# A change to a kernel

A Trainium2 kernel in Tile for eight cores. Each change is traced through the code before it is run; then its result is given, and at the end why.

## The inputs

From the reference program:

~~~python
D_MODEL = 2048
BATCH = 1
SEQ = 256
DEPTH = 1
CONV_CH = D_MODEL // 2
CONV_K = 31
HEAD_DIM = 128
HEADS_PER_GROUP = 4
DILATED_GROUPS = ((128, 1), (512, 4), (2048, 16))
N_GROUPS = len(DILATED_GROUPS)
N_ATTN_HEADS = HEADS_PER_GROUP * N_GROUPS
ATTN_WIDTH = N_ATTN_HEADS * HEAD_DIM
ATTN_OUT_WIDTH = HEADS_PER_GROUP * HEAD_DIM
BAND_BLOCK = 128
OFF_Q = 2 * CONV_CH
OFF_K = OFF_Q + ATTN_WIDTH
OFF_V = OFF_K + ATTN_WIDTH
OFF_G = OFF_V + ATTN_WIDTH
IN_COLS = OFF_G + 2 * D_MODEL
PEER_HEADS = 8
PEER_NKEYS = 128
PEER_EXPERTS = PEER_NKEYS * PEER_NKEYS
PEER_TOPK = 16
PEER_QDIM = 256
PEER_HALF = PEER_QDIM // 2
PEER_CHUNK = 128
EPS = 1e-6
kernel_name = "hybrid_conv_dilatedattn_peer_adaln"
_drawn_inputs = setup_float32
def setup_float32(seed: int = 0) -> dict:
    key = jax.random.key(0)
    ks = jax.random.split(key, 24)
    D, L = D_MODEL, DEPTH
    nrm = lambda k, shape, s: jax.random.normal(k, shape, jnp.float32) * s
    return {
        "x": nrm(ks[0], (BATCH, SEQ, D), 1.0),
        "c": nrm(ks[1], (BATCH, D), 1.0),
        "norm1_g": 1.0 + nrm(ks[2], (L, D), 0.02),
        "norm2_g": 1.0 + nrm(ks[3], (L, D), 0.02),
        "w_ada": nrm(ks[4], (L, D, 6 * D), 0.5 * D ** -0.5),
        "b_ada": nrm(ks[5], (L, 6 * D), 0.01),
        "w_in": nrm(ks[6], (L, D, IN_COLS), D ** -0.5),
        "conv_dw": nrm(ks[7], (L, CONV_K, CONV_CH), CONV_K ** -0.5),
        "conv_db": nrm(ks[8], (L, CONV_CH), 0.01),
        "conv_ln_g": 1.0 + nrm(ks[9], (L, CONV_CH), 0.02),
        "conv_ln_b": nrm(ks[10], (L, CONV_CH), 0.01),
        "w_conv_out": nrm(ks[11], (L, CONV_CH, D), CONV_CH ** -0.5),
        "b_conv_out": nrm(ks[12], (L, D), 0.01),
        "q_norm_g": 1.0 + nrm(ks[13], (L, N_ATTN_HEADS, HEAD_DIM), 0.02),
        "k_norm_g": 1.0 + nrm(ks[14], (L, N_ATTN_HEADS, HEAD_DIM), 0.02),
        "w_attn_o": nrm(ks[15], (L, ATTN_OUT_WIDTH, D), ATTN_OUT_WIDTH ** -0.5),
        "w_out": nrm(ks[16], (L, D, D), D ** -0.5),
        "peer_w_q": nrm(ks[17], (L, D, PEER_HEADS * PEER_QDIM), D ** -0.5),
        "peer_sub_keys": nrm(ks[18], (L, PEER_HEADS, 2, PEER_NKEYS, PEER_HALF), PEER_HALF ** -0.5),
        "peer_w_up": nrm(ks[19], (L, PEER_EXPERTS, D), D ** -0.5),
        "peer_w_down": nrm(ks[20], (L, PEER_EXPERTS, D), PEER_HEADS ** -0.5),
    }
def setup_float32(seed=0):
    import zlib
    import numpy as np
    out = dict(_drawn_inputs(seed))
    spreads = {}
    factors = {'norm1_g': 8.0,
     'norm2_g': 22.509,
     'b_ada': 6.273,
     'conv_db': 35.296,
     'conv_ln_g': 25.219,
     'conv_ln_b': 52.955,
     'b_conv_out': 37.258,
     'q_norm_g': 8.0,
     'k_norm_g': 8.0}
    for name, (base, spread) in spreads.items():
        noise = np.random.default_rng([zlib.crc32(name.encode()), seed]).standard_normal(out[name].shape)
        drawn = base * np.exp(spread * noise) if base else spread * noise
        out[name] = __import__('jax').numpy.asarray(drawn.astype(out[name].dtype))
    for name, factor in factors.items():
        out[name] = (out[name] * factor).astype(out[name].dtype)
    return out
def setup_inputs():
    return {k: jnp.asarray(v).astype(jnp.bfloat16) for k, v in setup_float32(0).items()}
~~~

## The kernel

This version passes the check below. Parts that the changes do not touch are left out, as marked.

~~~python
import contextlib
import concourse.bass as bass
from concourse import mybir
from concourse.masks import make_identity
G8 = [list(range(8))]
E8 = ("core_a", "core_b", "hbm")
F32 = mybir.dt.float32
F16 = mybir.dt.float16
BF = mybir.dt.bfloat16
I32 = mybir.dt.int32
U32 = mybir.dt.uint32
A = mybir.ActivationFunctionType
O = mybir.AluOpType
AX = mybir.AxisListType
EPS = 1e-6
DEPTH = 4
OFF_Q, OFF_K, OFF_V, OFF_G = 2048, 3584, 5120, 6656
def input_shard_spec():
    return {
        "norm2_g": (None, E8),
        "conv_dw": (None, None, E8),
        "conv_db": (None, E8),
# ... lines 23 to 32 left out
    }
def exchange(tc, items):
    with tc.collective(replica_groups=G8, shared_outs=[it[0] for it in items], sems=len(items)) as cc:
        incs = []
        for sem, (o, i, kind, pat) in zip(cc.sems, items):
            incs.append(cc.remote_dma_broadcast_einops(o, i, remote_sem=sem, **{kind: pat}))
        return [cc.wait_inc(sem, inc, acquire=[it[0]]) for sem, inc, it in zip(cc.sems, incs, items)]
def kernel(tc, ins, outs):
    nc = tc.nc
    ET = mybir.EngineType
    with tc.manual_schedule(engines={ET.PE, ET.DVE, ET.Activation, ET.SP}):
        _body(tc, ins, outs)
def _body(tc, ins, outs):
    nc = tc.nc
    V, S, P, T = nc.vector, nc.scalar, nc.gpsimd, nc.tensor
    flight, holds = [], []
    def behind(i, other, why):
        tc.add_manual_dep(i.ins, other.ins.name, mybir.DependencyInfo(mybir.DependencyClass.Sync, mybir.DependencyReason.DATA), reason=why)
    depth = [DEPTH]
    def load(out, in_):
        i = nc.sync.dma_start(out=out, in_=in_)
        if len(flight) >= depth[0]:
            behind(i, flight[-depth[0]], "load depth")
        while holds:
            behind(i, holds.pop(), "exchange first")
        flight.append(i)
    def rsqrt(o, x_, tmp, n):
        V.tensor_single_scalar(tmp[:, 0:n].bitcast(I32), x_.bitcast(I32), 1, op=O.arith_shift_right)
        V.tensor_scalar(o.bitcast(I32), tmp[:, 0:n].bitcast(I32), -1.0, 1597463007.0, op0=O.mult, op1=O.add)
        for _ in range(2):
            V.tensor_tensor(tmp[:, 0:n], o, o, op=O.mult)
            V.scalar_tensor_tensor(tmp[:, 0:n], tmp[:, 0:n], -0.5, x_, op0=O.mult, op1=O.mult)
            V.scalar_tensor_tensor(o, tmp[:, 0:n], 1.5, o, op0=O.add, op1=O.mult)
    out = outs[0]
    with contextlib.ExitStack() as es:
        cst = es.enter_context(tc.sbuf_pool(name="cst", bufs=1))
        big = es.enter_context(tc.sbuf_pool(name="big", bufs=1))
        upp = es.enter_context(tc.sbuf_pool(name="upp", bufs=1))
        act = es.enter_context(tc.sbuf_pool(name="act", bufs=1))
        sm = es.enter_context(tc.sbuf_pool(name="sm", bufs=1))
        ps = es.enter_context(tc.psum_pool(name="ps", bufs=1))
        K = 1024
        def pa(name, bufs=4):
            return ps.tile([128, 512], F32, name=name, tag="a", bufs=bufs)
        def ptr(name, dt=F16):
            return ps.tile([128, 1024], dt, name=name, tag="t", bufs=2)
        def pss(name, shape=(128, 512), dt=F32):
            return ps.tile(list(shape), dt, name=name, tag="s", bufs=2)
        cT = cst.tile([128, 16], BF, name="cT")
        nc.sync.dma_start(out=cT[:], in_=ins["c"][0].rearrange("(p j) -> p j", p=128))
        vecB = cst.tile([34, 128], BF, name="vecB")
# ... lines 84 to 88 left out
        x = act.tile([128, 2, 2048], BF, name="x", offset=0)
        wada = ins["w_ada"][0].rearrange("(p j) n -> p j n", p=128)
        ada = [upp.tile([128, 16, 256], BF, name=f"ada{c}", offset=c * 8 * K) for c in range(5)]
        def load_ada(c):
            for h in range(4):
                load(ada[c][:, h * 4:h * 4 + 4], wada[:, h * 4:h * 4 + 4, bass.ds(pid * 256 + c * 2048, 256)])
        for a_ in range(2):
# ... lines 96 to 99 left out
        vecA = cst.tile([16, 128], BF, name="vecA")
        sdma(out=vecA[:], in_=ins["norm1_g"][0].rearrange("(j p) -> j p", p=128))
        bad = cst.tile([6, 256], BF, name="bad")
# ... lines 103 to 108 left out
        win = ins["w_in"][0].rearrange("(k p) n -> p k n", p=128)
        def load_w(dst, col, w=256, step=4):
            for h in range(0, 16, step):
                load(dst[:, h:h + step], win[:, h:h + step, bass.ds(col, w)])
        wg = big.tile([128, 2, 16, 128], BF, name="wg", offset=0)
        wqk = big.tile([128, 16, 512], BF, name="wqk", offset=8 * K)
        wv = big.tile([128, 16, 256], BF, name="wv", offset=24 * K)
        wgt = big.tile([128, 2, 16, 256], BF, name="wgt", offset=32 * K)
# ... lines 117 to 121 left out
        vecC = cst.tile([8, 128], BF, name="vecC")
# ... lines 123 to 126 left out
        skey = sm.tile([128, 2, 128], BF, name="skey")
# ... lines 128 to 131 left out
        wao = big.tile([128, 4, 256], BF, name="wao", offset=60 * K)
        load(wao[:], ins["w_attn_o"][0].rearrange("(r p) n -> p r n", p=128))
        wco = big.tile([128, 8, 256], BF, name="wco", offset=56 * K)
        for h in range(2):
            load(wco[:, h * 4:h * 4 + 4], ins["w_conv_out"][0].rearrange("(r p) n -> p r n", p=128)[:, h * 4:h * 4 + 4])
        xo = sm.tile([128, 2, 256], BF, name="xo")
# ... lines 138 to 141 left out
        id32 = cst.tile([128, 128], F32, name="id32")
        make_identity(nc, id32[:])
        iota = cst.tile([128, 128], F16, name="iota")
        P.iota(iota[:], pattern=[[1, 128]], base=0, channel_multiplier=0, allow_small_or_imprecise_dtypes=True)
        dist = act.tile([128, 512], I32, name="dist", offset=24 * K)
        P.iota(dist[:].rearrange("p (a b) -> p a b", a=2), pattern=[[128, 2], [-1, 256]], base=0, channel_multiplier=1)
        id16 = cst.tile([128, 128], F16, name="id16")
        V.tensor_copy(id16[:], id32[:])
        idb = cst.tile([128, 128], BF, name="idb")
        V.tensor_copy(idb[:], id32[:])
        ones = cst.tile([128, 128], F32, name="ones")
        V.memset(ones[:], 1.0)
        wrm = cst.tile([128, 512], BF, name="wrm")
        V.memset(wrm[:], 0.5)
        def warm(n):
            pw = pa("pw")
            for _ in range(n):
                T.matmul(pw[:], idb[:], wrm[:], start=True, stop=True)
        u = sm.tile([128, 286], F16, name="u")
        V.memset(u[:, 0:30], 0.0)
        th = sm.tile([128, 16], F32, name="th")
        S.activation(th[:], cT[:], A.Tanh, scale=0.5)
        sc_ = sm.tile([128, 16], F32, name="sc_")
        V.scalar_tensor_tensor(sc_[:], th[:], 1.0, cT[:], op0=O.add, op1=O.mult)
        sil = cst.tile([128, 16, 2], F16, name="sil")
        V.tensor_scalar(sil[:, :, 0], sc_[:], 0.5, None, op0=O.mult)
        V.scalar_tensor_tensor(sil[:, :, 1], sc_[:], 0.5, sil[:, :, 0], op0=O.mult, op1=O.subtract)
        xss = sm.tile([128, 2, 2], F32, name="xss")
        xn = act.tile([128, 2, 2048], F16, name="xn", offset=8 * K)
        xsc = act.tile([128, 2, 1024], F32, name="xsc", offset=16 * K)
        for a_ in range(2):
# ... lines 173 to 175 left out
        xr = sm.tile([128, 2], F32, name="xr")
        xs1 = sm.tile([128, 2], F32, name="xs1")
        rtmp = sm.tile([128, 8], F32, name="rtmp")
# ... lines 179 to 181 left out
        for a_ in range(2):
# ... lines 183 to 185 left out
        for ct in range(2):
            T.transpose(vpa[:, 64 + 6 * ct:70 + 6 * ct], bad[:, ct * 128:(ct + 1) * 128], idb[0:6, 0:6])
        vTA = cst.tile([128, 28], F32, name="vTA")
# ... lines 189 to 192 left out
        mod = cst.tile([128, 6, 2], F32, name="mod")
        def gemv(chs, name):
            n = len(chs)
            gp = pss(name)
            for i, c in enumerate(chs):
                for j in range(16):
                    for ct in range(2):
                        T.matmul(gp[:, (i * 2 + ct) * 2:(i * 2 + ct) * 2 + 2], ada[c][:, j, ct * 128:(ct + 1) * 128],
                                 sil[:, j, :], start=(i == 0 and j == 0 and ct == 0), stop=(j == 15), skip_group_check=True)
            gv = gp[:, 0:4 * n].rearrange("p (c t) -> p c t", t=2)
            c0 = chs[0]
            mv = mod[:, c0:c0 + n, :].rearrange("p a b -> p (a b)")
            V.tensor_copy(mv, gv[:, :, 0])
            V.tensor_tensor(mv, mv, gv[:, :, 1], op=O.add)
            V.tensor_tensor(mod[:, c0:c0 + n, :], mod[:, c0:c0 + n, :], bada[:, c0:c0 + n, :], op=O.add)
# ... lines 208 to 210 left out
        vT = cst.tile([128, 42], F32, name="vT")
        V.tensor_copy(vT[:, 0:34], vps[:, 0:34])
        lnh = cst.tile([128, 2], F32, name="lnh")
        V.tensor_scalar(lnh[:], vT[:, 32:34], 0.5, None, op0=O.mult)
        dg = upp.tile([128, 31, 128], BF, name="dg", offset=48 * K)
        def taps(k0, k1):
            for k in range(k0, k1):
                V.tensor_scalar(dg[:, k, :], idb[:], vT[:, k:k + 1], 0.5, op0=O.mult, op1=O.mult)
        taps(0, 12)
        xT = []
        for q in range(4):
            pt = ps.tile([128, 4, 256], F16, name=f"xT{q}", tag="a", bufs=4)
# ... lines 223 to 226 left out
        m1r = sm.tile([128, 8, 4], F32, name="m1r")
        exchange(tc, [(m1r[:], mod[:, 0:2, :].rearrange("p a b -> p (a b)"), "repeat", "R p f -> S p R f")])
        a1 = sm.tile([128, 16], F32, name="a1")
# ... lines 230 to 232 left out
        hT = act.tile([128, 16, 256], F16, name="hT", offset=16 * K)
# ... lines 234 to 240 left out
        qss = sm.tile([128, 2, 4], F32, name="qss")
        qn = upp.tile([128, 2, 512], F16, name="qn", offset=56 * K)
        vv = sm.tile([128, 2, 256], F16, name="vv")
        sq_ = sm.tile([128, 2, 128], F32, name="sq_")
        qr = sm.tile([128, 2, 4], F32, name="qr")
        pqk = [pa("pqk0"), None]
        def qk(a_, n0, n1):
            for n in range(n0, n1):
                k = korder[n]
                T.matmul(pqk[a_][:], hT[:, k, a_ * 128:(a_ + 1) * 128], wqk[:, k, :], start=(n == 0), stop=(n == 15))
        def qksq(a_):
            for i in range(4):
                S.activation(sq_[:, i % 2, :], pqk[a_][:, i * 128:(i + 1) * 128], A.Square, accum_out=qss[:, a_, i:i + 1])
# ... lines 254 to 259 left out
        msk = act.tile([128, 3, 512], F32, name="msk", offset=26 * K)
        dtmp = act.tile([128, 512], I32, name="dtmp", offset=32 * K)
# ... lines 262 to 267 left out
        bias = upp.tile([128, 2, 256], F32, name="bias", offset=62 * K)
# ... lines 269 to 283 left out
        tg = sm.tile([128, 256], F32, name="tg")
# ... lines 285 to 288 left out
        qkg = cst.tile([128, 2], F32, name="qkg")
        V.scalar_tensor_tensor(qkg[:], vT[:, 38:40], 128.0 ** -0.5, vT[:, 40:42], op0=O.mult, op1=O.mult)
        qkT = act.tile([128, 4, 256], F16, name="qkT", offset=32 * K)
        ptq = [ptr("ptq0"), ptr("ptq1")]
        for a_ in range(2):
# ... lines 294 to 299 left out
        md = sm.tile([128, 8], F32, name="md")
        mdv = md[:].rearrange("p (a j t) -> p a j t", a=2, j=2)
        nm = sm.tile([128, 4], F32, name="nm")
        sb_ = act.tile([128, 4, 256], F32, name="sb_", offset=28 * K)
        pr = upp.tile([128, 4, 256], F16, name="pr", offset=58 * K)
        prT = upp.tile([128, 4, 256], F16, name="prT", offset=60 * K)
        def score(ix):
            a_, j = ix // 2, ix % 2
            p_ = pss(f"psc{ix}")
            T.matmul(p_[:, 0:256], qkT[:, j, a_ * 128:(a_ + 1) * 128], qkT[:, 2 + j, :], start=True, stop=True)
            V.tensor_tensor(sb_[:, ix, :], p_[:, 0:256], bias[:, a_, :], op=O.add)
            V.reduce_max(mdv[:, a_, j, 0:1], sb_[:, ix, :], axis=AX.X)
            V.tensor_scalar(nm[:, ix:ix + 1], mdv[:, a_, j, 0:1], -1.0, None, op0=O.mult)
            S.activation(pr[:, ix, :], sb_[:, ix, :], A.Exp, bias=nm[:, ix:ix + 1], accum_out=mdv[:, a_, j, 1:2])
        def probT(ix):
            a_ = ix // 2
            pt = ptr(f"ptp{ix}")
            for kk in range(a_ + 1):
                T.transpose(pt[:, kk * 128:(kk + 1) * 128], pr[:, ix, kk * 128:(kk + 1) * 128], id16[:])
            S.copy(prT[:, ix, 0:(a_ + 1) * 128], pt[:, 0:(a_ + 1) * 128])
        def attnv(ix):
            a_, j = ix // 2, ix % 2
            for kk in range(a_ + 1):
                T.matmul(po[:, ix * 128:(ix + 1) * 128], prT[:, ix, kk * 128:(kk + 1) * 128], vv[:, kk, j * 128:(j + 1) * 128],
                         start=(kk == 0), stop=(kk == a_))
        tgt = act.tile([128, 4, 256], F32, name="tgt", offset=24 * K)
        pgt = [pa("pgt0"), None]
        def gate(i, ct):
            for k in range(16):
                T.matmul(pgt[i][:, ct * 256:(ct + 1) * 256], wgt[:, i, k, ct * 128:(ct + 1) * 128], hT[:, k, :],
                         start=(k == 0), stop=(k == 15))
        pc = pa("pc")
        def conv(k0, k1):
            for k in range(k0, k1):
                T.matmul(pc[:, 0:256], dg[:, k, :], u[:, k:k + 256], start=(k == 0), stop=(k == 30))
        conv(0, 16)
        score(0)
        score(1)
        conv(16, 31)
        score(2)
        score(3)
        cv = big.tile([128, 2, 256], F32, name="cv", offset=0)
        S.activation(cv[:, 0, :], pc[:, 0:256], A.Identity, bias=vT[:, 31:32])
        S.activation(cv[:, 1, :], pc[:, 0:256], A.Square, bias=vT[:, 31:32])
        mdr = sm.tile([128, 8, 8], F32, name="mdr")
        exchange(tc, [(mdr[:], md[:], "repeat", "R p f -> S p R f")])
        pv = pa("pv")
        def vproj(a_):
            for k in range(16):
                T.matmul(pv[:, a_ * 256:(a_ + 1) * 256], hT[:, k, a_ * 128:(a_ + 1) * 128], wv[:, k, :], start=(k == 0), stop=(k == 15))
        vproj(0)
        pst = pss("pst", (1, 512))
        T.matmul(pst[:], ones[:, 0:1], cv[:].rearrange("p a b -> p (a b)"), start=True, stop=True)
        cst_s = big.tile([1, 512], F32, name="cst_s", offset=2 * K)
        V.tensor_copy(cst_s[:], pst[:])
        str_ = big.tile([8, 512], F32, name="str_", offset=4 * K)
        exchange(tc, [(str_[:], cst_s[:], "repeat", "R p f -> S (R p) f")])
        probT(0)
        probT(1)
        vproj(1)
        S.copy(vv[:].rearrange("p a b -> p (a b)"), pv[:])
        probT(2)
        probT(3)
        po = pa("po")
        for ix in range(4):
            attnv(ix)
        gate(0, 0)
        m6 = mdr[:, 0:6, :].rearrange("p (g b) (c t) -> p g b c t", b=2, t=2)
        M = sm.tile([128, 2, 4], F32, name="M")
        V.tensor_tensor(M[:], m6[:, 0, :, :, 0], m6[:, 1, :, :, 0], op=O.max)
        V.tensor_tensor(M[:], M[:], m6[:, 2, :, :, 0], op=O.max)
        ex = sm.tile([128, 3, 2, 4], F32, name="ex")
# ... lines 372 to 374 left out
        pls = pss("pls")
        for a_ in range(2):
            for t_ in range(2):
                T.matmul(pls[:, a_ * 2 + t_:a_ * 2 + t_ + 1], str_[:, t_ * 256 + a_ * 128:t_ * 256 + (a_ + 1) * 128], ones[0:8, 0:1],
                         start=True, stop=True)
        st = sm.tile([128, 2, 2], F32, name="st")
        V.tensor_scalar(st[:].rearrange("p a b -> p (a b)"), pls[:, 0:4], 1.0 / 1024, None, op0=O.mult)
        m2 = sm.tile([128, 2], F32, name="m2")
        V.tensor_tensor(m2[:], st[:, :, 0], st[:, :, 0], op=O.mult)
        V.tensor_tensor(m2[:], st[:, :, 1], m2[:], op=O.subtract)
        V.tensor_scalar(m2[:], m2[:], 0.0, EPS, op0=O.max, op1=O.add)
        zs = sm.tile([128, 3, 2, 4], F32, name="zs")
        for g in range(3):
            V.tensor_tensor(zs[:, g], ex[:, g], m6[:, g, :, :, 1], op=O.mult)
        zz = sm.tile([128, 2, 4], F32, name="zz")
# ... lines 390 to 392 left out
        fo = sm.tile([128, 4], F32, name="fo")
        V.tensor_tensor(fo[:], ex[:].rearrange("p g b c -> p (g b) c")[:, bass.ds(unit, 1), :].rearrange("p a c -> p (a c)"),
                        zz[:, bass.ds(par, 1), :].rearrange("p a c -> p (a c)"), op=O.mult)
        of = sm.tile([128, 4, 128], F16, name="of")
        for ix in range(4):
            V.tensor_scalar(of[:, ix, :], po[:, ix * 128:(ix + 1) * 128], fo[:, ix:ix + 1], None, op0=O.mult)
        lnr = sm.tile([128, 4], F32, name="lnr")
        rsqrt(lnr[:, 0:2], m2[:], rtmp, 2)
        V.tensor_tensor(lnr[:, 2:4], lnr[:, 0:2], st[:, :, 0], op=O.mult)
        gate(0, 1)
        pot = ptr("pot")
# ... lines 404 to 406 left out
        oT = sm.tile([128, 512], F16, name="oT")
        S.copy(oT[:], pot[:, 0:512])
        orr = act.tile([128, 8, 512], F16, name="orr", offset=8 * K)
        exchange(tc, [(orr[:], oT[:], "repeat", "R p f -> S p R f")])
        wo = big.tile([128, 16, 256], BF, name="wo", offset=48 * K)
        for h in range(4):
            load(wo[:, h * 4:h * 4 + 4], ins["w_out"][0].rearrange("(k p) n -> p k n", p=128)[:, h * 4:h * 4 + 4])
        S.activation(tgt[:, 0:2, :].rearrange("p a b -> p (a b)"), pgt[0][:], A.Tanh, scale=0.5)
        plb = pss("plb")
        for i in range(4):
            T.matmul(plb[:, i * 128:(i + 1) * 128], lnr[:, i:i + 1].to_broadcast([128, 128]), id32[:], start=True, stop=True)
        ln1 = big.tile([128, 256], F32, name="ln1", offset=6 * K)
# ... lines 419 to 421 left out
        ln2 = big.tile([128, 256], F32, name="ln2", offset=7 * K)
        S.activation(ln2[:], ln1[:], A.Tanh)
        uf = sm.tile([128, 256], F16, name="uf")
        V.scalar_tensor_tensor(uf[:], ln2[:], 1.0, ln1[:], op0=O.add, op1=O.mult)
        ur = act.tile([128, 8, 256], F16, name="ur", offset=0)
        exchange(tc, [(ur[:], uf[:], "repeat", "R p f -> S p R f")])
        pgt[1] = pa("pgt1")
        gate(1, 0)
        gate(1, 1)
        S.activation(tgt[:, 2:4, :].rearrange("p a b -> p (a b)"), pgt[1][:], A.Tanh, scale=0.5)
        mg = sm.tile([128, 2, 256], F16, name="mg")
        yc = act.tile([128, 512], F32, name="yc", offset=4 * K)
        ya = act.tile([128, 512], F32, name="ya", offset=6 * K)
        pyc = pa("pyc")
        for ct in range(2):
            sl = slice(ct * 256, (ct + 1) * 256)
            for r in range(8):
                T.matmul(pyc[:, sl], wco[:, r, ct * 128:(ct + 1) * 128], ur[:, r, :], start=(r == 0), stop=(r == 7))
            S.activation(yc[:, sl], pyc[:, sl], A.Identity, bias=vT[:, 36 + ct:37 + ct])
        V.scalar_tensor_tensor(yc[:], tgt[:, 0:2, :].rearrange("p a b -> p (a b)"), 1.0, yc[:], op0=O.add, op1=O.mult)
        osum = sm.tile([128, 2, 512], F16, name="osum")
        o3 = orr[:, 0:6, :].rearrange("p (g b) f -> p g b f", b=2)
        V.tensor_tensor(osum[:], o3[:, 0], o3[:, 1], op=O.add)
        V.tensor_tensor(osum[:], osum[:], o3[:, 2], op=O.add)
        pya = pa("pya")
        for ct in range(2):
            sl = slice(ct * 256, (ct + 1) * 256)
            for h in range(4):
                T.matmul(pya[:, sl], wao[:, h, ct * 128:(ct + 1) * 128],
                         osum[:, h // 2, h % 2 * 256:(h % 2 + 1) * 256], start=(h == 0), stop=(h == 3))
            V.scalar_tensor_tensor(ya[:, sl], tgt[:, 2 + ct, :], 1.0, pya[:, sl], op0=O.add, op1=O.mult)
            V.tensor_tensor(mg[:, ct, :], yc[:, sl], ya[:, sl], op=O.add)
        mr = act.tile([128, 2, 8, 256], F16, name="mr", offset=16 * K)
        arrived = exchange(tc, [(mr[:, ct], mg[:, ct, :], "repeat", "R p f -> S p R f") for ct in range(2)])
        holds.append(arrived[-1])
        wq = sm.tile([128, 16, 256], BF, name="wq", tag="wq")
        for h in range(4):
            load(wq[:, h * 4:h * 4 + 4], ins["peer_w_q"][0].rearrange("(p k) n -> p k n", p=128)[:, h * 4:h * 4 + 4])
        raw = []
        def load_up(q):
            off = (8, 16, 24, 32, 40, 0, 56, 48)[q] * K
            if q in PEQ:
                t = big.tile([128, 2, 2048], BF, name=f"upr{q}", offset=off)
                raw.append(t)
                for i in range(2):
                    for h in range(2):
                        e = q * 2 + i
                        load(t[:, i, h * 1024:(h + 1) * 1024], ins["peer_w_up"][0, e * 128:(e + 1) * 128, h * 1024:(h + 1) * 1024])
                return
            t = big.tile([128, 8, 512], BF, name=f"upr{q}", offset=off)
            raw.append(t)
            for b in range(4):
                load(t[b * 32:(b + 1) * 32], ins["peer_w_up"][0, q * 256:(q + 1) * 256, b * 512:(b + 1) * 512].rearrange("(g e) f -> e g f", g=8))
        upT = []
        PEQ = ()
        def up_turn():
            e = len(upT)
            if e // 2 in PEQ:
                t = upp.tile([128, 16, 128], BF, name=f"upT{e}", offset=e * 4 * K)
                for h in range(2):
                    pt = ptr(f"ptu{e}_{h}", BF)
                    for k in range(8):
                        T.transpose(pt[:, k * 128:(k + 1) * 128], raw[e // 2][:, e % 2, h * 8 + k:2048:16], idb[:])
                    S.copy(t[:, h * 8:h * 8 + 8, :].rearrange("p a b -> p (a b)"), pt[:])
                upT.append([t[:, k, :] for k in range(16)])
                return
            t = upp.tile([128, 8, 4, 32], I32, name=f"upT{e}", offset=e * 4 * K)
            src = raw[e // 2][:, (e % 2) * 4:(e % 2) * 4 + 4, :].rearrange("p g f -> p (g f)").bitcast(I32)
            V.transpose(t[:].rearrange("p c g e -> p g c e"), src.rearrange("p (g i c) -> p g c i", g=4, i=32))
            v = t[:].rearrange("p c g e -> p (c g e)").bitcast(BF).rearrange("p (c n s) -> p c s n", c=8, s=2)
            upT.append([v[:, k // 2, k % 2, :] for k in range(16)])
        load_up(0)
        load_up(1)
        gemv([2, 3, 4], "gp2")
        modr = sm.tile([128, 2, 256], F32, name="modr")
        v2 = sm.tile([128, 2, 2], F32, name="v2")
        V.scalar_tensor_tensor(v2[:, 1], mod[:, 4, :], 1.0, vT[:, 34:36], op0=O.add, op1=O.mult)
        V.tensor_scalar(v2[:, 0], mod[:, 2, :], 0.5, None, op0=O.mult)
        vh = sm.tile([128, 2, 2, 2], F16, name="vh")
        V.tensor_copy(vh[:, 0], v2[:])
        V.tensor_tensor(vh[:, 1], v2[:], vh[:, 0], op=O.subtract)
        warm(4)
        pmb = pss("pmb")
        for i in range(2):
            for ct in range(2):
# ... lines 507 to 511 left out
        for ct in range(2):
            T.matmul(psh[0:1, ct * 128:(ct + 1) * 128], mod[:, 3, ct:ct + 1], id32[:], start=True, stop=True)
        shr = sm.tile([1, 256], F32, name="shr")
        S.copy(shr[:], psh[0:1, 0:256])
        ptm = pa("ptm")
        x1 = sm.tile([128, 2, 256], F32, name="x1")
        xq = act.tile([128, 2, 256], F32, name="xq", offset=10 * K)
        xa = sm.tile([128, 2, 256], F16, name="xa")
        ss = sm.tile([128, 2], F32, name="ss")
        x1q = act.tile([128, 2, 256], F32, name="x1q", offset=6 * K)
        ga2 = act.tile([128, 256], F32, name="ga2", offset=12 * K)
        xoa = act.tile([128, 2, 256], F32, name="xoa", offset=13 * K)
        V.tensor_tensor(ga2[:], modr[:, 0, :], modr[:, 1, :], op=O.mult)
        V.tensor_tensor(xoa[:], xo[:], modr[:, 1, :].unsqueeze(1).to_broadcast([128, 2, 256]), op=O.mult)
        for a_ in range(2):
# ... lines 527 to 536 left out
        sh16 = sm.tile([16, 16], F16, name="sh16")
        S.copy(sh16[:], psh[0:16, 256:272])
        xaT = act.tile([16, 2, 16, 128], F16, name="xaT", offset=8 * K)
        for a_ in range(2):
            pxt = [ps.tile([128, 8, 128], F16, name=f"pxt{a_}{h}", tag="ta"[a_], bufs=(2, 4)[a_]) for h in range(2)]
# ... lines 542 to 545 left out
        ssr = sm.tile([128, 8, 2], F32, name="ssr")
        sh2r = sm.tile([128, 16], F16, name="sh2r")
        xr2 = act.tile([128, 2, 16, 128], F16, name="xr2", offset=0)
        arrived = exchange(tc, [(ssr[:], ss[:], "repeat", "R p f -> S p R f")]
                           + [(xr2[:, a_].rearrange("p k t -> p (k t)"), xaT[:, a_].rearrange("p k t -> p (k t)"),
                               "repeat", "R p f -> S (R p) f") for a_ in range(2)]
                           + [(sh2r[:], sh16[:], "repeat", "R p f -> S (R p) f")])
        skT = cst.tile([128, 2, 128], BF, name="skT")
        skp = ptr("skp", BF)
        for a_ in range(2):
            T.transpose(skp[:, a_ * 128:(a_ + 1) * 128], skey[:, a_, :], idb[:])
        S.copy(skT[:].rearrange("p a b -> p (a b)"), skp[:, 0:256])
        warm(10)
        up_turn()
        up_turn()
        st2 = sm.tile([128, 2], F32, name="st2")
        V.reduce_sum(st2[:], ssr[:].rearrange("p r a -> p a r"), axis=AX.X)
        r2 = sm.tile([128, 2], F32, name="r2")
        V.tensor_scalar(st2[:], st2[:], 1.0 / 2048, EPS, op0=O.mult, op1=O.add)
        rsqrt(r2[:], st2[:], rtmp, 2)
        up_turn()
        pnb = pss("pnb")
        for a_ in range(2):
            T.matmul(pnb[:, a_ * 128:(a_ + 1) * 128], r2[:, a_:a_ + 1].to_broadcast([128, 128]), id32[:], start=True, stop=True)
        warm(4)
        rs = sm.tile([128, 256], F16, name="rs")
        V.tensor_copy(rs[:], pnb[:, 0:256])
        h2 = act.tile([128, 16, 258], F16, name="h2", offset=24 * K)
# ... lines 574 to 582 left out
        x1h = sm.tile([128, 2, 256], F16, name="x1h")
        x1l = sm.tile([128, 2, 256], F16, name="x1l")
        qT = sm.tile([128, 2, 256], F16, name="qT")
        qb = sm.tile([128, 2], F32, name="qb")
# ... lines 587 to 592 left out
        sc = act.tile([128, 4, 128], F32, name="sc", offset=12 * K)
        psc = pa("pscore")
        for a_ in range(2):
# ... lines 596 to 599 left out
        ga = act.tile([128, 16, 256], F16, name="ga", offset=16 * K)
        ub = sm.tile([128, 16], F32, name="ub")
        def up(e):
            p_ = pa(f"pu{e}")
            for k in range(16):
                T.matmul(p_[:, 0:257], upT[e][k], h2[:, k, 0:257], start=(k == 0), stop=(k == 15))
            S.copy(ub[:, e:e + 1], p_[:, 256:257])
            S.activation(ga[:, e, :], p_[:, 0:256], A.Gelu, bias=ub[:, e:e + 1])
        ada.append(sm.tile([128, 16, 256], BF, name="ada5", tag="wq"))
        load_ada(5)
        sct = sm.tile([128, 2, 128], F32, name="sct")
        tv = sm.tile([128, 4, 16], F32, name="tv")
        ti = sm.tile([128, 4, 16], U32, name="ti")
# ... lines 613 to 627 left out
        tf = sm.tile([128, 4, 16], F16, name="tf")
        V.tensor_copy(tf[:], ti[:])
        lst = act.tile([16, 3, 256], F16, name="lst", offset=14 * K)
        cand = act.tile([128, 2, 16, 16], F32, name="cand", offset=8 * K)
        cdt = act.tile([128, 2, 256], F32, name="cdt", offset=10 * K)
        top = sm.tile([128, 2, 16], F32, name="top")
        ci = sm.tile([128, 2, 16], U32, name="ci")
        for a_ in range(2):
# ... lines 636 to 638 left out
        for a_ in range(2):
            V.max(top[:, a_, 0:8], cf[a_])
        for a_ in range(2):
            V.match_replace(out=cdt[:, a_], in_to_replace=top[:, a_, 0:8], in_values=cf[a_], imm_value=-3e38)
        for a_ in range(2):
            V.max(top[:, a_, 8:16], cdt[:, a_])
        ee = sm.tile([128, 2, 16], F32, name="ee")
        e2 = sm.tile([128, 2, 16], F32, name="e2")
        es_ = sm.tile([128, 2], F32, name="es_")
        V.tensor_tensor(ee[:], top[:], top[:, :, 0:1].to_broadcast([128, 2, 16]), op=O.subtract)
        S.activation(ee[:], ee[:], A.Tanh, scale=0.5)
        for a_ in range(2):
# ... lines 651 to 654 left out
        cij = sm.tile([128, 2, 2, 16], U32, name="cij")
        V.tensor_single_scalar(cij[:, 0], ci[:], 4, op=O.logical_shift_right)
        V.tensor_single_scalar(cij[:, 1], ci[:], 15, op=O.bitwise_and)
        cfl = sm.tile([128, 2, 32], F16, name="cfl")
        V.tensor_copy(cfl[:], cij[:].rearrange("p i a k -> p i (a k)"))
        oh = sm.tile([128, 2, 32, 16], F16, name="oh")
        ef = sm.tile([128, 2, 32], F32, name="ef")
# ... lines 662 to 664 left out
        pk = sm.tile([128, 3, 2, 16], F16, name="pk")
# ... lines 666 to 684 left out
        lr = sm.tile([128, 3, 32], F16, name="lr")
# ... lines 686 to 689 left out
        lrf = sm.tile([128, 3, 32], F32, name="lrf")
        V.tensor_copy(lrf[:], lr[:])
        oh1 = upp.tile([128, 32, 128], F16, name="oh1", offset=0)
        oh2 = upp.tile([128, 32, 128], F16, name="oh2", offset=8 * K)
        gs = upp.tile([128, 8, 16, 32], F16, name="gs", offset=16 * K)
        gr = upp.tile([128, 8, 16, 32], F16, name="gr", offset=24 * K)
        osq = sm.tile([128, 2, 4, 128], F16, name="osq")
        def onehots(q):
            for t in range(q * 4, q * 4 + 4):
                V.tensor_scalar(oh1[:, t, :], iota[:], lrf[:, 0, t:t + 1], lrf[:, 2, t:t + 1], op0=O.is_equal, op1=O.mult)
                if q in (0, 1, 2, 7):
                    S.activation(osq[:, q % 2, t % 4, :], iota[:], A.Square, scale=-1.0, bias=lrf[:, 1, t:t + 1])
                else:
                    (P if q in (3, 4, 5, 6) else V).tensor_scalar(oh2[:, t, :], iota[:], lrf[:, 1, t:t + 1], None, op0=O.is_equal)
            if q in (0, 1, 2, 7):
                S.activation(oh2[:, q * 4:q * 4 + 4, :].rearrange("p a b -> p (a b)"), osq[:, q % 2].rearrange("p a b -> p (a b)"),
                             A.Relu, scale=-1.0, bias=ones[:, 0:1])
        qorder = (0, 3, 1, 4, 2, 5, 7, 6)
        def outer(n):
            q = qorder[n]
            p_ = pss(f"pG{q}")
            for i in range(4):
                T.matmul(p_[:, i * 128:(i + 1) * 128], oh2[:, q * 4 + i, :], oh1[:, q * 4 + i, :], start=True, stop=True)
            dst = gs[:, :, :, q * 4:q * 4 + 4].rearrange("p s n t -> p t (s n)")
            if n % 2:
                V.tensor_copy(dst, p_[:].rearrange("p (t n) -> p t n", t=4))
            else:
                S.copy(dst, p_[:].rearrange("p (t n) -> p t n", t=4))
        onehots(0)
        onehots(3)
        up(7)
        onehots(1)
        up_turn()
        up(8)
        onehots(4)
        onehots(2)
        up_turn()
        up(9)
        onehots(5)
# ... lines 729 to 731 left out
        onehots(7)
        up_turn()
        up(11)
        outer(2)
        outer(3)
        onehots(6)
        up_turn()
        up(12)
        outer(4)
# ... lines 741 to 745 left out
        exchange(tc, [(gr[:].rearrange("p s n t -> p s (n t)"), gs[:].rearrange("p s n t -> p s (n t)"), "rearrange", "R P S F -> S P R F")])
# ... lines 747 to 751 left out
        idg = sm.tile([128, 2, 128], F16, name="idg")
        for ct in range(2):
            S.activation(idg[:, ct, :], id32[:], A.Identity, scale=mod[:, 5, ct:ct + 1])
        wd = []
        for q in range(8):
            t = big.tile([128, 2, 2048], BF, name=f"wd{q}", offset=(8, 16, 24, 32, 40, 0, 56, 48)[q] * K)
            for i in range(2):
                e = q * 2 + i
                for h in range(2):
                    load(t[:, i, h * 1024:(h + 1) * 1024], ins["peer_w_down"][0, e * 128:(e + 1) * 128, h * 1024:(h + 1) * 1024])
                wd.append(t[:, i, :])
        for a_ in range(2):
            for h in range(2):
                v = ga[:, h * 8:h * 8 + 8, a_ * 128:(a_ + 1) * 128].rearrange("p e (r t) -> p e r t", r=4)
                V.tensor_tensor(v, v, gr[:, a_ * 4:a_ * 4 + 4, h * 8:h * 8 + 8, :].rearrange("p r e t -> p e r t"), op=O.mult)
# ... lines 767 to 770 left out
        for c, (t0, n) in enumerate(chunks):
            o_ = (0, 4, 6)[c]
            sp.append(upp.tile([128, 2, 8, n], F16, name=f"sp{c}", offset=(32 + o_) * K))
            rp.append(upp.tile([128, 2, 8, n], F16, name=f"rp{c}", offset=(40 + o_) * K))
            fr.append(upp.tile([n, 8, 256], BF, name=f"fr{c}", offset=(48 + 4 * c) * K))
        def scatter(c, cts):
            exchange(tc, [(rp[c][:, ct], sp[c][:, ct], "rearrange", "R P S F -> S P R F") for ct in cts])
        pf = {}
        def begin(c):
            t0, n = chunks[c]
            pf[c] = pss(f"pf{c}")
            for l, v in enumerate((x1h, x1l)):
                T.matmul(pf[c][0:n, 0:256], id16[:, t0 % 128:t0 % 128 + n], v[:, t0 // 128, :], start=(l == 0), stop=False, skip_group_check=True)
        def finish(c):
            t0, n = chunks[c]
            for ct in range(2):
                for r in range(8):
                    T.matmul(pf[c][0:n, ct * 128:(ct + 1) * 128], rp[c][:, ct, r, :], idg[:, ct, :], start=False, stop=(r == 7), skip_group_check=True)
            fs = sm.tile([n, 256], BF, name=f"fs{c}")
            V.tensor_copy(fs[:], pf[c][0:n, 0:256])
            exchange(tc, [(fr[c][:], fs[:], "repeat", "R p f -> S p R f")])
            nc.sync.dma_start(out=out[0][t0:t0 + n, :].rearrange("p (r f) -> p r f", r=8), in_=fr[c][:])
        def evac(k, o_, i_):
            if k % 2:
                V.tensor_copy(o_, i_)
            else:
                S.copy(o_, i_)
# ... lines 798 to 828 left out
~~~

## The check

Each version is built for the chip and then run in the instruction-level simulator with its race detector on. The run must end, and the outputs must be finite and agree with the reference within bounds. A version can fail by a data race, a semaphore race, a deadlock, NaN or inf, wrong values, a read of memory that it has not written, or a refusal by the build. The simulator fills memory that was never written with NaN and refuses most reads of bytes that still belong to an earlier tile. Tile gives a tile its slot at its first write; tiles of one tag take their slots in the order in which the code first writes them, while other ready work may be reordered; a deadlock over slots is found when the kernel is built. The race detector takes semaphore waits and drains, with what follows from them, as order. Queue order serves between TensorE's matmuls and transposes, except in the row-tile case below; on another engine it does not order a compute instruction's write after an earlier compute instruction's read, whatever the distance. It also counts as data races, when nothing orders them, two engines on one PSUM bank and 32-partition quadrant, reads included; two matmuls from different row tiles of one tiling mode into one bank and quadrant; and two Pool instructions in which different Q7 cores both read or both write the same 16 partitions, the cores being counted from each operand's start partition. A wait on an engine's compute instruction covers its earlier compute instructions. Most reads of SBUF or PSUM bytes last written under another tensor's name are refused, padding included.

## Change 1, to the kernel above

~~~diff
--- before.py
+++ after.py
@@ -332,38 +332,38 @@
         def conv(k0, k1):
             for k in range(k0, k1):
                 T.matmul(pc[:, 0:256], dg[:, k, :], u[:, k:k + 256], start=(k == 0), stop=(k == 30))
-        conv(0, 16)
-        score(0)
-        score(1)
-        conv(16, 31)
-        score(2)
-        score(3)
-        cv = big.tile([128, 2, 256], F32, name="cv", offset=0)
-        S.activation(cv[:, 0, :], pc[:, 0:256], A.Identity, bias=vT[:, 31:32])
-        S.activation(cv[:, 1, :], pc[:, 0:256], A.Square, bias=vT[:, 31:32])
-        mdr = sm.tile([128, 8, 8], F32, name="mdr")
-        exchange(tc, [(mdr[:], md[:], "repeat", "R p f -> S p R f")])
         pv = pa("pv")
         def vproj(a_):
             for k in range(16):
                 T.matmul(pv[:, a_ * 256:(a_ + 1) * 256], hT[:, k, a_ * 128:(a_ + 1) * 128], wv[:, k, :], start=(k == 0), stop=(k == 15))
+        conv(0, 6)
+        score(0)
+        score(1)
+        conv(6, 31)
+        cv = big.tile([128, 2, 256], F32, name="cv", offset=0)
+        S.activation(cv[:, 0, :], pc[:, 0:256], A.Identity, bias=vT[:, 31:32])
+        S.activation(cv[:, 1, :], pc[:, 0:256], A.Square, bias=vT[:, 31:32])
+        score(2)
+        score(3)
+        probT(0)
+        probT(1)
         vproj(0)
+        mdr = sm.tile([128, 8, 8], F32, name="mdr")
+        exchange(tc, [(mdr[:], md[:], "repeat", "R p f -> S p R f")])
         pst = pss("pst", (1, 512))
         T.matmul(pst[:], ones[:, 0:1], cv[:].rearrange("p a b -> p (a b)"), start=True, stop=True)
         cst_s = big.tile([1, 512], F32, name="cst_s", offset=2 * K)
         V.tensor_copy(cst_s[:], pst[:])
         str_ = big.tile([8, 512], F32, name="str_", offset=4 * K)
         exchange(tc, [(str_[:], cst_s[:], "repeat", "R p f -> S (R p) f")])
-        probT(0)
-        probT(1)
+        probT(2)
+        probT(3)
         vproj(1)
         S.copy(vv[:].rearrange("p a b -> p (a b)"), pv[:])
-        probT(2)
-        probT(3)
+        gate(0, 0)
         po = pa("po")
         for ix in range(4):
             attnv(ix)
-        gate(0, 0)
         m6 = mdr[:, 0:6, :].rearrange("p (g b) (c t) -> p g b c t", b=2, t=2)
         M = sm.tile([128, 2, 4], F32, name="M")
         V.tensor_tensor(M[:], m6[:, 0, :, :, 0], m6[:, 1, :, :, 0], op=O.max)
@@ -372,17 +372,6 @@
         for g in range(3):
             V.tensor_tensor(ex[:, g], m6[:, g, :, :, 0], M[:], op=O.subtract)
         S.activation(ex[:], ex[:], A.Exp)
-        pls = pss("pls")
-        for a_ in range(2):
-            for t_ in range(2):
-                T.matmul(pls[:, a_ * 2 + t_:a_ * 2 + t_ + 1], str_[:, t_ * 256 + a_ * 128:t_ * 256 + (a_ + 1) * 128], ones[0:8, 0:1],
-                         start=True, stop=True)
-        st = sm.tile([128, 2, 2], F32, name="st")
-        V.tensor_scalar(st[:].rearrange("p a b -> p (a b)"), pls[:, 0:4], 1.0 / 1024, None, op0=O.mult)
-        m2 = sm.tile([128, 2], F32, name="m2")
-        V.tensor_tensor(m2[:], st[:, :, 0], st[:, :, 0], op=O.mult)
-        V.tensor_tensor(m2[:], st[:, :, 1], m2[:], op=O.subtract)
-        V.tensor_scalar(m2[:], m2[:], 0.0, EPS, op0=O.max, op1=O.add)
         zs = sm.tile([128, 3, 2, 4], F32, name="zs")
         for g in range(3):
             V.tensor_tensor(zs[:, g], ex[:, g], m6[:, g, :, :, 1], op=O.mult)
@@ -396,10 +385,20 @@
         of = sm.tile([128, 4, 128], F16, name="of")
         for ix in range(4):
             V.tensor_scalar(of[:, ix, :], po[:, ix * 128:(ix + 1) * 128], fo[:, ix:ix + 1], None, op0=O.mult)
+        pls = pss("pls")
+        for a_ in range(2):
+            for t_ in range(2):
+                T.matmul(pls[:, a_ * 2 + t_:a_ * 2 + t_ + 1], str_[:, t_ * 256 + a_ * 128:t_ * 256 + (a_ + 1) * 128], ones[0:8, 0:1],
+                         start=True, stop=True)
+        st = sm.tile([128, 2, 2], F32, name="st")
+        V.tensor_scalar(st[:].rearrange("p a b -> p (a b)"), pls[:, 0:4], 1.0 / 1024, None, op0=O.mult)
+        m2 = sm.tile([128, 2], F32, name="m2")
+        V.tensor_tensor(m2[:], st[:, :, 0], st[:, :, 0], op=O.mult)
+        V.tensor_tensor(m2[:], st[:, :, 1], m2[:], op=O.subtract)
+        V.tensor_scalar(m2[:], m2[:], 0.0, EPS, op0=O.max, op1=O.add)
         lnr = sm.tile([128, 4], F32, name="lnr")
         rsqrt(lnr[:, 0:2], m2[:], rtmp, 2)
         V.tensor_tensor(lnr[:, 2:4], lnr[:, 0:2], st[:, :, 0], op=O.mult)
-        gate(0, 1)
         pot = ptr("pot")
         for ix in range(4):
             a_, j = ix // 2, ix % 2
@@ -408,9 +407,7 @@
         S.copy(oT[:], pot[:, 0:512])
         orr = act.tile([128, 8, 512], F16, name="orr", offset=8 * K)
         exchange(tc, [(orr[:], oT[:], "repeat", "R p f -> S p R f")])
-        wo = big.tile([128, 16, 256], BF, name="wo", offset=48 * K)
-        for h in range(4):
-            load(wo[:, h * 4:h * 4 + 4], ins["w_out"][0].rearrange("(k p) n -> p k n", p=128)[:, h * 4:h * 4 + 4])
+        gate(0, 1)
         S.activation(tgt[:, 0:2, :].rearrange("p a b -> p (a b)"), pgt[0][:], A.Tanh, scale=0.5)
         plb = pss("plb")
         for i in range(4):
@@ -424,35 +421,14 @@
         uf = sm.tile([128, 256], F16, name="uf")
         V.scalar_tensor_tensor(uf[:], ln2[:], 1.0, ln1[:], op0=O.add, op1=O.mult)
         ur = act.tile([128, 8, 256], F16, name="ur", offset=0)
-        exchange(tc, [(ur[:], uf[:], "repeat", "R p f -> S p R f")])
+        arrived = exchange(tc, [(ur[:], uf[:], "repeat", "R p f -> S p R f")])
         pgt[1] = pa("pgt1")
         gate(1, 0)
         gate(1, 1)
         S.activation(tgt[:, 2:4, :].rearrange("p a b -> p (a b)"), pgt[1][:], A.Tanh, scale=0.5)
-        mg = sm.tile([128, 2, 256], F16, name="mg")
-        yc = act.tile([128, 512], F32, name="yc", offset=4 * K)
-        ya = act.tile([128, 512], F32, name="ya", offset=6 * K)
-        pyc = pa("pyc")
-        for ct in range(2):
-            sl = slice(ct * 256, (ct + 1) * 256)
-            for r in range(8):
-                T.matmul(pyc[:, sl], wco[:, r, ct * 128:(ct + 1) * 128], ur[:, r, :], start=(r == 0), stop=(r == 7))
-            S.activation(yc[:, sl], pyc[:, sl], A.Identity, bias=vT[:, 36 + ct:37 + ct])
-        V.scalar_tensor_tensor(yc[:], tgt[:, 0:2, :].rearrange("p a b -> p (a b)"), 1.0, yc[:], op0=O.add, op1=O.mult)
-        osum = sm.tile([128, 2, 512], F16, name="osum")
-        o3 = orr[:, 0:6, :].rearrange("p (g b) f -> p g b f", b=2)
-        V.tensor_tensor(osum[:], o3[:, 0], o3[:, 1], op=O.add)
-        V.tensor_tensor(osum[:], osum[:], o3[:, 2], op=O.add)
-        pya = pa("pya")
-        for ct in range(2):
-            sl = slice(ct * 256, (ct + 1) * 256)
-            for h in range(4):
-                T.matmul(pya[:, sl], wao[:, h, ct * 128:(ct + 1) * 128],
-                         osum[:, h // 2, h % 2 * 256:(h % 2 + 1) * 256], start=(h == 0), stop=(h == 3))
-            V.scalar_tensor_tensor(ya[:, sl], tgt[:, 2 + ct, :], 1.0, pya[:, sl], op0=O.add, op1=O.mult)
-            V.tensor_tensor(mg[:, ct, :], yc[:, sl], ya[:, sl], op=O.add)
-        mr = act.tile([128, 2, 8, 256], F16, name="mr", offset=16 * K)
-        arrived = exchange(tc, [(mr[:, ct], mg[:, ct, :], "repeat", "R p f -> S p R f") for ct in range(2)])
+        wo = big.tile([128, 16, 256], BF, name="wo", offset=48 * K)
+        for h in range(4):
+            load(wo[:, h * 4:h * 4 + 4], ins["w_out"][0].rearrange("(k p) n -> p k n", p=128)[:, h * 4:h * 4 + 4])
         holds.append(arrived[-1])
         wq = sm.tile([128, 16, 256], BF, name="wq", tag="wq")
         for h in range(4):
@@ -490,8 +466,6 @@
             V.transpose(t[:].rearrange("p c g e -> p g c e"), src.rearrange("p (g i c) -> p g c i", g=4, i=32))
             v = t[:].rearrange("p c g e -> p (c g e)").bitcast(BF).rearrange("p (c n s) -> p c s n", c=8, s=2)
             upT.append([v[:, k // 2, k % 2, :] for k in range(16)])
-        load_up(0)
-        load_up(1)
         gemv([2, 3, 4], "gp2")
         modr = sm.tile([128, 2, 256], F32, name="modr")
         v2 = sm.tile([128, 2, 2], F32, name="v2")
@@ -500,7 +474,6 @@
         vh = sm.tile([128, 2, 2, 2], F16, name="vh")
         V.tensor_copy(vh[:, 0], v2[:])
         V.tensor_tensor(vh[:, 1], v2[:], vh[:, 0], op=O.subtract)
-        warm(4)
         pmb = pss("pmb")
         for i in range(2):
             for ct in range(2):
@@ -513,16 +486,44 @@
             T.matmul(psh[0:1, ct * 128:(ct + 1) * 128], mod[:, 3, ct:ct + 1], id32[:], start=True, stop=True)
         shr = sm.tile([1, 256], F32, name="shr")
         S.copy(shr[:], psh[0:1, 0:256])
+        ga2 = act.tile([128, 256], F32, name="ga2", offset=28 * K)
+        xoa = act.tile([128, 2, 256], F32, name="xoa", offset=29 * K)
+        V.tensor_tensor(ga2[:], modr[:, 0, :], modr[:, 1, :], op=O.mult)
+        V.tensor_tensor(xoa[:], xo[:], modr[:, 1, :].unsqueeze(1).to_broadcast([128, 2, 256]), op=O.mult)
+        mg = sm.tile([128, 2, 256], F16, name="mg")
+        yc = act.tile([128, 512], F32, name="yc", offset=4 * K)
+        ya = act.tile([128, 512], F32, name="ya", offset=6 * K)
+        osum = sm.tile([128, 2, 512], F16, name="osum")
+        o3 = orr[:, 0:6, :].rearrange("p (g b) f -> p g b f", b=2)
+        V.tensor_tensor(osum[:], o3[:, 0], o3[:, 1], op=O.add)
+        V.tensor_tensor(osum[:], osum[:], o3[:, 2], op=O.add)
+        pya = pa("pya")
+        for ct in range(2):
+            sl = slice(ct * 256, (ct + 1) * 256)
+            for h in range(4):
+                T.matmul(pya[:, sl], wao[:, h, ct * 128:(ct + 1) * 128],
+                         osum[:, h // 2, h % 2 * 256:(h % 2 + 1) * 256], start=(h == 0), stop=(h == 3))
+            V.scalar_tensor_tensor(ya[:, sl], tgt[:, 2 + ct, :], 1.0, pya[:, sl], op0=O.add, op1=O.mult)
+        pyc = pa("pyc")
+        for ct in range(2):
+            sl = slice(ct * 256, (ct + 1) * 256)
+            for r in range(8):
+                T.matmul(pyc[:, sl], wco[:, r, ct * 128:(ct + 1) * 128], ur[:, r, :], start=(r == 0), stop=(r == 7))
+            S.activation(yc[:, sl], pyc[:, sl], A.Identity, bias=vT[:, 36 + ct:37 + ct])
+            V.scalar_tensor_tensor(yc[:, sl], tgt[:, ct, :], 1.0, yc[:, sl], op0=O.add, op1=O.mult)
+            V.tensor_tensor(mg[:, ct, :], yc[:, sl], ya[:, sl], op=O.add)
+        mr = act.tile([128, 2, 8, 256], F16, name="mr", offset=16 * K)
+        arrived = exchange(tc, [(mr[:, ct], mg[:, ct, :], "repeat", "R p f -> S p R f") for ct in range(2)])
+        holds.append(arrived[-1])
+        load_up(0)
+        load_up(1)
+        warm(10)
         ptm = pa("ptm")
         x1 = sm.tile([128, 2, 256], F32, name="x1")
         xq = act.tile([128, 2, 256], F32, name="xq", offset=10 * K)
         xa = sm.tile([128, 2, 256], F16, name="xa")
         ss = sm.tile([128, 2], F32, name="ss")
         x1q = act.tile([128, 2, 256], F32, name="x1q", offset=6 * K)
-        ga2 = act.tile([128, 256], F32, name="ga2", offset=12 * K)
-        xoa = act.tile([128, 2, 256], F32, name="xoa", offset=13 * K)
-        V.tensor_tensor(ga2[:], modr[:, 0, :], modr[:, 1, :], op=O.mult)
-        V.tensor_tensor(xoa[:], xo[:], modr[:, 1, :].unsqueeze(1).to_broadcast([128, 2, 256]), op=O.mult)
         for a_ in range(2):
             for i, k in enumerate([0, 2, 4, 6, 8, 10, 12, 14, 1, 3, 5, 7, 9, 11, 13, 15]):
                 T.matmul(ptm[:, a_ * 256:(a_ + 1) * 256], mr[:, k % 2, k // 2, a_ * 128:(a_ + 1) * 128], wo[:, k, :],
@@ -557,12 +558,12 @@
         S.copy(skT[:].rearrange("p a b -> p (a b)"), skp[:, 0:256])
         warm(10)
         up_turn()
-        up_turn()
         st2 = sm.tile([128, 2], F32, name="st2")
         V.reduce_sum(st2[:], ssr[:].rearrange("p r a -> p a r"), axis=AX.X)
         r2 = sm.tile([128, 2], F32, name="r2")
         V.tensor_scalar(st2[:], st2[:], 1.0 / 2048, EPS, op0=O.mult, op1=O.add)
         rsqrt(r2[:], st2[:], rtmp, 2)
+        up_turn()
         up_turn()
         pnb = pss("pnb")
         for a_ in range(2):
@@ -691,8 +692,8 @@
         V.tensor_copy(lrf[:], lr[:])
         oh1 = upp.tile([128, 32, 128], F16, name="oh1", offset=0)
         oh2 = upp.tile([128, 32, 128], F16, name="oh2", offset=8 * K)
-        gs = upp.tile([128, 8, 16, 32], F16, name="gs", offset=16 * K)
-        gr = upp.tile([128, 8, 16, 32], F16, name="gr", offset=24 * K)
+        gs = upp.tile([128, 2, 8, 16, 16], F16, name="gs", offset=16 * K)
+        gr = upp.tile([128, 2, 8, 16, 16], F16, name="gr", offset=24 * K)
         osq = sm.tile([128, 2, 4, 128], F16, name="osq")
         def onehots(q):
             for t in range(q * 4, q * 4 + 4):
@@ -704,36 +705,42 @@
             if q in (0, 1, 2, 7):
                 S.activation(oh2[:, q * 4:q * 4 + 4, :].rearrange("p a b -> p (a b)"), osq[:, q % 2].rearrange("p a b -> p (a b)"),
                              A.Relu, scale=-1.0, bias=ones[:, 0:1])
-        qorder = (0, 3, 1, 4, 2, 5, 7, 6)
+        qorder = (0, 3, 1, 2, 4, 5, 7, 6)
         def outer(n):
             q = qorder[n]
             p_ = pss(f"pG{q}")
             for i in range(4):
                 T.matmul(p_[:, i * 128:(i + 1) * 128], oh2[:, q * 4 + i, :], oh1[:, q * 4 + i, :], start=True, stop=True)
-            dst = gs[:, :, :, q * 4:q * 4 + 4].rearrange("p s n t -> p t (s n)")
+            dst = gs[:, q // 4, :, :, q % 4 * 4:q % 4 * 4 + 4].rearrange("p s n t -> p t (s n)")
             if n % 2:
                 V.tensor_copy(dst, p_[:].rearrange("p (t n) -> p t n", t=4))
             else:
                 S.copy(dst, p_[:].rearrange("p (t n) -> p t n", t=4))
+        def half(u):
+            exchange(tc, [(gr[:, u].rearrange("p s n t -> p s (n t)"), gs[:, u].rearrange("p s n t -> p s (n t)"), "rearrange", "R P S F -> S P R F")])
+        def weigh(u, a_, h):
+            v = ga[:, h * 8:h * 8 + 8, a_ * 128:(a_ + 1) * 128].rearrange("p e (r u t) -> p u e r t", r=4, u=2)[:, u]
+            V.tensor_tensor(v, v, gr[:, u, a_ * 4:a_ * 4 + 4, h * 8:h * 8 + 8, :].rearrange("p r e t -> p e r t"), op=O.mult)
         onehots(0)
         onehots(3)
         up(7)
         onehots(1)
         up_turn()
         up(8)
+        onehots(2)
+        up_turn()
+        up(9)
         onehots(4)
-        onehots(2)
-        up_turn()
-        up(9)
-        onehots(5)
         up(10)
         outer(0)
         outer(1)
-        onehots(7)
+        onehots(5)
         up_turn()
         up(11)
         outer(2)
         outer(3)
+        half(0)
+        onehots(7)
         onehots(6)
         up_turn()
         up(12)
@@ -743,7 +750,7 @@
         up(13)
         outer(6)
         outer(7)
-        exchange(tc, [(gr[:].rearrange("p s n t -> p s (n t)"), gs[:].rearrange("p s n t -> p s (n t)"), "rearrange", "R P S F -> S P R F")])
+        half(1)
         while len(upT) < 16:
             up_turn()
         up(14)
@@ -760,10 +767,13 @@
                 for h in range(2):
                     load(t[:, i, h * 1024:(h + 1) * 1024], ins["peer_w_down"][0, e * 128:(e + 1) * 128, h * 1024:(h + 1) * 1024])
                 wd.append(t[:, i, :])
-        for a_ in range(2):
-            for h in range(2):
-                v = ga[:, h * 8:h * 8 + 8, a_ * 128:(a_ + 1) * 128].rearrange("p e (r t) -> p e r t", r=4)
-                V.tensor_tensor(v, v, gr[:, a_ * 4:a_ * 4 + 4, h * 8:h * 8 + 8, :].rearrange("p r e t -> p e r t"), op=O.mult)
+        weigh(0, 0, 0)
+        weigh(1, 0, 0)
+        weigh(0, 0, 1)
+        weigh(1, 0, 1)
+        for h in range(2):
+            for u_ in range(2):
+                weigh(u_, 1, h)
         S.copy(x1h[:], x1[:])
         V.tensor_tensor(x1l[:], x1[:], x1h[:], op=O.subtract)
         chunks = [(0, 128), (128, 64), (192, 64)]
~~~

### Trace

1. Hunks in order.
 - Attention/conv: conv splits 6/25, `cv` activations move before `score(2)`, `probT` calls move earlier, `gate(0, 0)` now precedes `attnv`. Tags a, s, t; sb_, pr, prT, md.
 - `pls`/`st`/`m2` block moves below `of`; `gate(0, 1)` moves after the `orr` exchange.
 - `wo` load moves after `gate(1, 1)`; the `ur` wait becomes a hold for the `wq` loads. The yc/ya/mr block leaves this place.
 - `load_up(0)`, `load_up(1)`, `warm(4)` leave; gemv now comes before the merge.
 - ga2/xoa move to act 28K/29K and earlier; merge block re-enters with pya before pyc, yc per half; loads and `warm(10)` follow.
 - One `up_turn` moves past rsqrt.
 - gs/gr become [128,2,8,16,16]; qorder, onehots order, `half`, `weigh`; one exchange becomes two.

2. Do the "a" banks still rotate without a cycle? First writes run pc, pv (`vproj(0)`), pgt0 (`gate(0, 0)`), po, then pgt1. At po's first write the live tiles are at most pc, pv and pgt0, with four buffers. pc ends with the two `cv` activations, which ScalarE reaches after exps 0 and 1 only; pv ends with `S.copy(vv...)`. pgt1 comes after po's readers in `of` are issued, and pc and pv are then free. No wait here points at a later instruction.

3. Tag "t": ptp0, ptp1, ptp2, ptp3, pot, two buffers. ptp2 needs `S.copy(prT[:, 0...` done. ScalarE order is exp0, exp1, cv, cv, exp2, exp3, copy0, copy1, copy2, copy3, vv. The cv activations wait for conv 30; TensorE issues that before `score(2)`. exp2 waits for VectorE's reduce, which waits for psc2 only. copy0 waits for probT(0), behind score(3) on TensorE. The vv copy waits for `vproj(1)`, which follows probT(3) and needs nothing from vv. attnv follows both. Closed, acyclic.

4. Tag "s": psc0 to psc3, pst, pls, plb, gp2, pmb. psc2 needs the add of score 0 done, ahead in VectorE's queue. The order of pst, pls, plb is unchanged by the move. `pls` needs str_, whose exchange is issued long before; VectorE now waits for mdr first, and that exchange does not depend on str_.

5. Do interleaved groups harm each other in a bank? `gate(0, 1)` starts with start=True in pgt0's bank after `gate(0, 0)` has closed. The Trainium skill's PSUM page says such a start clears bits and not data, so the first half stays. The same holds for pv with probT between its halves: probT writes another bank. conv's open group is in pc, scores are elsewhere.

6. Moved bytes: cv at big 0..2K, cst_s 2..4K, str_ 4..6K, all in wg (0..8K). cv's write follows conv 30, which reads u; wg's readers produce u in left-out lines, and the tile release orders them.

7. ga2 at act 28..29K and xoa at 29..31K: who holds those bytes? sb_ (28..32K), last read by exp3, earlier. tgt is 24..28K: 4*256*4 = 4096 bytes, so it ends exactly where ga2 starts. h2 starts at 24K with 16*258*2 = 8256 bytes and does cover them; are ga2 and xoa still needed then? Their uses fall in left-out lines before h2's writes, as the old names show nothing later in the printed code. Why move them? The old 12K/13K lay in orr (8..16K), and `o3` now reads orr after ga2 is written; the new offsets avoid that. mr (16..24K) and hT are clear of them.

8. ga2 reads modr and xoa reads xo and modr. modr's write is in left-out lines between `pmb` and `psh`, before the new place. yc at 4..6K, ya at 6..8K, ur at 0..4K are disjoint. x1q (6K) and xq (10K) come after ya and orr are consumed, in left-out lines.

9. Merge: ya[:, sl] is now written for both halves before pyc starts. For ct = 0: activation yc[:,0:256], then `tgt[:, ct, :]` (256 columns) times yc, then mg[:,0] = yc + ya. ct = 1 uses tgt[:,1] with 256:512. The old flat tgt[:, 0:2] gave the same pairing. TensorE writing pyc columns 256:512 while ScalarE reads 0:256 shares a bank; Tile orders same-bank pairs inside one tensor, so this serialises. No fault.

10. psh stays live across the merge, and its tag is unseen. If it is "a", then psh, pya, pyc, pw fill four buffers and ptm must wait; pya and pyc are released by VectorE and ScalarE work already queued, pw by its own matmuls. If "s", the merge takes no "s" tile. Either way free slots appear.

11. Holds: the `wo` loads are issued before `holds.append(arrived[-1])`, so the first `wq` load waits for ur's arrival. The ur exchange needs uf, which needs nothing from wq. The second hold is consumed by the first load of `load_up(0)`; mr needs mg, which needs wao, wco, ur, orr, and gemv's ada 2 to 4, all loaded earlier. ptm needs wo, loaded earlier too. No cycle on SP.

12. up_turn count: one, rsqrt, then two; three as before. raw[0], raw[1] supply e = 0..3 from both loads, issued earlier.

13. gs layout: q = 0 writes gs[:,0,:,:,0:4]; q = 3 writes [:,0,..,12:16]; q = 4 [:,1,..,0:4]; q = 7 [:,1,..,12:16]. Token 4q+i equals 16u + 4(q%4) + i. s stride is 256 and n stride 16, so (s n) merges into 128, matching p_. Size 2*8*16*16*2 = 8192 bytes, as before.

14. Does half(0) see all its data? qorder[0:4] = 0, 3, 1, 2, all u = 0, and outer(0..3) are printed before `half(0)`. onehots 0, 3, 1, 2 precede them. The second half is 4, 5, 7, 6; onehots 4, 5, 7, 6 precede outer(4). outer(5) is in left-out lines 741 to 745. osq slots go 0,1,0,1 with tracked reuse. Pool's onehots all start at partition 0.

15. gr at 24..32K covers upT6 and upT7; up(7) is issued before, up(6) in left-out lines. gs covers upT4 and upT5. half(0) reads gs[:,0] while outer(4) writes gs[:,1]: disjoint 4096-byte ranges. The two exchanges take separate collectives and shared outputs, like md and str_ back to back; how sems are recycled is not printed.

16. weigh: ga view "(r u t)" with r=4, u=2, t=16: token r*32+u*16+t. gr[:,u, a*4+r, e, t] is the sender r's half u. Shapes are [128,8,4,16] on both sides. Calls cover (u,a,h): four with a=0, four with a=1, each once. Multiplication occurs once per element.

17. Every new order closes. The riskiest access is `half(0)` reading gs[:, 0]; `qorder = (0, 3, 1, 2, 4, 5, 7, 6)` closes it. Next is ga2/xoa, closed by `offset=28 * K` over a finished sb_. What remains open lies in unprinted lines. The forecast is a pass.

Verdict before the run: it passes the check (chance of passing: 83 in 100).

### Result

The version passed the check.

## Why change 1 passed

A near version deadlocked:

~~~text
concourse.bass_interp.DeadlockException: Deadlock detected!
Tile ga2_986 (needed by I-988, InstTensorTensor from kernel.py::491) is waiting for a slot of tag 'offset=12288 bytes=1024 bufs=1 align_bytes=32' of pool 'act' (bufs=1); live tiles on the bytes of that tag's free slots: orr_780.
If tiles on the same bytes must be live at the same time, give one of them other bytes, for example with offset= or a larger ring window.
Core 0, ins I-989, InstTensorTensor from kernel.py::492 deadlocked waiting for instruction I-988, InstTensorTensor from kernel.py::491 to start in instruction I-989
[cut]
~~~

From that version to this one:

~~~diff
--- before.py
+++ after.py
@@ -487,6 +487,6 @@
         shr = sm.tile([1, 256], F32, name="shr")
         S.copy(shr[:], psh[0:1, 0:256])
-        ga2 = act.tile([128, 256], F32, name="ga2", offset=12 * K)
-        xoa = act.tile([128, 2, 256], F32, name="xoa", offset=13 * K)
+        ga2 = act.tile([128, 256], F32, name="ga2", offset=28 * K)
+        xoa = act.tile([128, 2, 256], F32, name="xoa", offset=29 * K)
         V.tensor_tensor(ga2[:], modr[:, 0, :], modr[:, 1, :], op=O.mult)
         V.tensor_tensor(xoa[:], xo[:], modr[:, 1, :].unsqueeze(1).to_broadcast([128, 2, 256]), op=O.mult)
~~~

The riskiest place is the bytes of `ga2` and `xoa`. The change writes both before the merge block, so before `V.tensor_tensor(osum[:], o3[:, 0], o3[:, 1], op=O.add)` and the add after it, the last printed reads of `orr`. `orr` takes 8*512*2 = 8192 bytes from 8K, so 8K to 16K.

The near version kept `offset=12 * K` and `offset=13 * K`, inside that range. Its message names the pair: `ga2_986`, needed by I-988, waits for a slot while `orr_780` is live. I-989, likely the `xoa` multiply, is stuck behind I-988. The `osum` adds that would end `orr` stand later in VectorE's code under `tc.manual_schedule`. Tile gives a slot at the first write, so the wait closes on itself; the rule comes from the check's text and the message. The deadlock is a build result and nothing reached a chip.

Now `ga2` takes 28K to 29K and `xoa` 29K to 31K. `tgt` (24K, 4096 bytes) ends at 28K, `mr` at 24K, and `sb_` (28K to 32K) was last read by the exps in `score`, long before.

The first kernel was safe at 12K because its merge block, with the `osum` adds, came before `ga2`'s first write.

The trace in hindsight. The forecast was right. Step 7 decided it: it set `ga2` and `xoa` against `orr`, `sb_` and `tgt` with byte ranges.

Step 3 is false in "waits for psc2 only": the add before the reduce also reads `bias[:, a_, :]`. Step 4 is false in "VectorE now waits for mdr first": in the first kernel the `M` operations on `m6` already stand before the write of `st`. Neither changes a closing.

Steps 6, 7, 8, 10, 14 and 15 rest partly on left-out lines: wg's readers, the uses of `ga2` and `xoa`, the write of `modr`, the tag of `psh`, `outer(5)` and `up(6)`. The passing result settles these doubts for the check, not for a chip.

To carry over. When a tile's first write is moved ahead of other work on the same engine, compare its `offset=` range with every tile whose last read now comes after that write, and give it bytes whose earlier tiles are already finished.
